# A change to a kernel

A Trainium2 kernel in raw Bass. Each change is traced through the code before it is run; then its result is given, and at the end why.

## The inputs

From the reference program:

~~~python
D_MODEL = 2048
BATCH = 1
SEQ = 256
DEPTH = 1
D_FF = 5632
A_HEADS = 8
A_HEAD_DIM = 128
Q_LORA = 512
KV_LORA = 256
IDX_HEADS = 16
IDX_DIM = 128
TOPK_MAX = 256
Q_BLOCK = 128
B_HEADS = 8
B_HEAD_DIM = 128
CONV_WIDTH = 4
CHUNK = 64
B_WIDTH = B_HEADS * B_HEAD_DIM
D_MIX = A_HEADS * A_HEAD_DIM + B_WIDTH
IN_SPLITS = (Q_LORA, KV_LORA, IDX_DIM, IDX_HEADS, B_WIDTH, B_WIDTH, B_WIDTH, B_WIDTH, B_HEADS, B_HEADS)
D_IN = sum(IN_SPLITS)
DEEPNORM_ALPHA = (2.0 * DEPTH) ** 0.25
DEEPNORM_BETA = (8.0 * DEPTH) ** -0.25
EPS = 1e-6
kernel_name = 'hybrid_dsa_gdn_macaron_block'
~~~

The reference program's inputs, by name, type and shape:

~~~text
x: float32 [1, 256, 2048]
ffn1_w_gate: float32 [1, 2048, 5632]
ffn1_w_up: float32 [1, 2048, 5632]
ffn1_w_down: float32 [1, 5632, 2048]
ln1_g: float32 [1, 2048]
ln1_b: float32 [1, 2048]
w_in: float32 [1, 2048, 5024]
q_norm_g: float32 [1, 512]
kv_norm_g: float32 [1, 256]
w_uq: float32 [1, 512, 8, 128]
w_uk: float32 [1, 8, 128, 256]
w_uv: float32 [1, 8, 256, 128]
w_q_idx: float32 [1, 512, 2048]
k_idx_ln_g: float32 [1, 128]
k_idx_ln_b: float32 [1, 128]
conv_w: float32 [1, 4, 3072]
a_log: float32 [1, 8]
dt_bias: float32 [1, 8]
o_norm_g: float32 [1, 128]
w_out: float32 [1, 2048, 2048]
ln2_g: float32 [1, 2048]
ln2_b: float32 [1, 2048]
ffn2_w_gate: float32 [1, 2048, 5632]
ffn2_w_up: float32 [1, 2048, 5632]
ffn2_w_down: float32 [1, 5632, 2048]
ln3_g: float32 [1, 2048]
ln3_b: float32 [1, 2048]
~~~

## The kernel

This version passes the check below. Parts that the changes do not touch are left out, as marked.

~~~python
from contextlib import ExitStack
import concourse.bass as bass
from concourse import mybir
ALU = mybir.AluOpType
ACT = mybir.ActivationFunctionType
F32 = mybir.dt.float32
F32R = mybir.dt.float32r
I32 = mybir.dt.int32
AX_X = mybir.AxisListType.X
P = 128
BANK = 512
EPS = 1e-6
# ... lines 13 to 29 left out
class Pair:
    def __init__(self, quads, first, second, head, groups):
        self.items, self.raws = [], []
        units = [(u, 0) for u in first] + [(u, 1) for u in second]
        def plain(at_a_time):
            some, units[:at_a_time] = units[:at_a_time], []
            for one in some:
                self.items.append(("unit", *one))
                self.raws.append(one)
        plain(head)
        for n, (a, b) in zip(groups, quads):
            some, units[:n] = units[:n], []
            q = quads.index((a, b))
            self.raws += [(a, 0), (a, 1), some[0], (b, 1), some[1], (b, 0), *some[2:]]
            forms = [("P1", "P5"), ("P7", "P3"), ("P6", "P2"), ("P4",)]
            for k in range(4):
                if k < len(some):
                    self.items.append(("unit", *some[k]))
                self.items += [(form, q, 0) for form in forms[k]]
        self.tail = len(self.items)
        plain(len(units))
        self.quads = quads
    def last(self, *wanted):
        return max(i for i, item in enumerate(self.items) if item in wanted)
    def raw_of(self, i):
        if i >= len(self.items):
            return i - len(self.items) + len(self.raws)
        what, x, c = self.items[i]
        if what == "unit":
            return self.raws.index((x, c))
        a, b = self.quads[x]
        return self.raws.index({"P1": (a, 0), "P7": (a, 1), "P2": (b, 0), "P3": (b, 1)}[what])
    def released_by(self, r):
        return max(i for i, (what, _, _) in enumerate(self.items)
                   if what not in ("P4", "P5", "P6") and self.raw_of(i) == r)
    def bank(self, i):
        what, _, c = self.items[i]
        return {"P2": (0, 0), "P3": (1, 0), "P4": (0, 1)}.get(what, what) if what != "unit" else c
    def touches(self, bank):
        return [i for i in range(len(self.items))
                if self.bank(i) == bank or (isinstance(bank, tuple) and self.bank(i) == bank[0])]
def ring_place(u, units, slots):
    if slots != SPLIT_SLOTS:
        return u % slots
    back = {0: 0, 1: 2, 2: 1}[units % slots]
    middle = max(1, units // 2)
    steps_back = min(max(u - middle, 0), back)
    return (u - 2 * steps_back) % slots
class Stream:
    def __init__(self, phases):
        self.phases = phases
        self.base = []
        self.loads = []
        at, loads = 0, [0] * RAW_SLOTS
        for ph in phases:
            self.base.append(at)
            self.loads.append(list(loads))
            at += ph.iters * ph.units
            for s in range(RAW_SLOTS):
                loads[s] += ph.iters * self.uses(ph, s)
    @staticmethod
    def uses(ph, s):
        return sum(ring_place(u, ph.raws, RAW_SLOTS) == s for u in range(ph.raws))
    def index(self, p, it, u):
        return it * self.phases[p].units + (self.base[p] + u)
    def loaded(self, p, it, u):
        n = self.phases[p].raws
        if u >= n:
            it, u = it + 1, u - n
        s = ring_place(u, n, RAW_SLOTS)
        earlier = sum(ring_place(v, n, RAW_SLOTS) == s for v in range(u))
        return it * (16 * self.uses(self.phases[p], s)) + 16 * (self.loads[p][s] + earlier + 1)
    def freed(self, p, it, u, slots):
        n = self.phases[p].places(slots)
        over = u >= n
        if over:
            it, u = it + 1, u - n
        s = ring_place(u, n, slots)
        same = [v for v in range(u) if ring_place(v, n, slots) == s]
        if same:
            c = same[-1] + 1
        else:
            prev = [v for v in range(n) if ring_place(v, n, slots) == s]
            c = prev[-1] - n + 1 if prev else -n
            if not over:
                if p > 0:
                    m = self.phases[p - 1].places(slots)
                    prev = [v for v in range(m) if ring_place(v, m, slots) == s]
                    before = prev[-1] - m + 1 if prev else -m
                    c = max(c, before) if self.phases[p].iters > 1 else before
                elif isinstance(it, int) and it == 0:
                    return None
        return it * n + (self.base[p] + c)
def hybrid_block(nc, x, x_t, ffn1_w_gate, ffn1_w_up, ffn1_w_down, ln1_g, ln1_b, w_in, q_norm_g, kv_norm_g,
                 w_uq, w_uk, w_uv, w_q_idx, k_idx_ln_g, k_idx_ln_b, conv_w, a_log, dt_bias, o_norm_g,
                 w_out, ln2_g, ln2_b, ffn2_w_gate, ffn2_w_up, ffn2_w_down, ln3_g, ln3_b, out):
    T = x.shape[1] // P
    D = x.shape[2]
    KT = D // P
    FF = ffn1_w_gate.shape[2]
    FT = FF // P
    QR = q_norm_g.shape[1]
    KR = kv_norm_g.shape[1]
    AH, AD = w_uq.shape[2], w_uq.shape[3]
    ID = k_idx_ln_g.shape[1]
    IH = w_q_idx.shape[2] // ID
    BH = a_log.shape[1]
    BD = o_norm_g.shape[1]
    BW = BH * BD
    TAPS = conv_w.shape[1]
    S = T * P
    RT = KR // P
    QT = QR // P
    A_COLS = QR + KR + ID + IH
    Z_COLS = BW + 2 * BH
    CONV_TILES = 3 * BW // P
    A_SCALE = AD ** -0.5
    W_SCALE = IH ** -0.5 * ID ** -0.5
    assert T == 2 and D == 2048 and FT == 44 and AD == P and BD == P and ID == P
    GATE_CHUNKS = FF // BANK
    OUT_CHUNKS = D // BANK
    KU = KT // UNIT_KT
    DOWN_U = FT // UNIT_KT
# ... lines 153 to 159 stand in the diff
    B_ITERS = 3 * BW // BANK
    F1GU, F1DA, F1DB, WA, WZ, WB, WC, WQI, WUQ, WO, F2GU, F2DA, F2DB = range(13)
    QI_CHUNKS, UQ_CHUNKS, QU = IH * ID // BANK, AH * AD // BANK, QT // UNIT_KT
    st = Stream([
        Phase("ffn1 gate and up", GATE_CHUNKS, 2 * KU, BANK),
        Phase("ffn1 down: chunks 0 and 1", 1, len(PAIRS[0].items), BANK, len(PAIRS[0].raws)),
        Phase("ffn1 down: chunks 2 and 3", 1, len(PAIRS[1].items), BANK, len(PAIRS[1].raws)),
        Phase("w_in: latents and index key", 1, A_ITERS * KU, A_W),
        Phase("w_in: end of z, a, b", 1, KU, C_W),
        Phase("w_in: q k v", B_ITERS, KU, BANK),
        Phase("w_in: z", C_ITERS, KU, C_W),
        Phase("w_q_idx", 1, QI_CHUNKS * QU, BANK),
        Phase("w_uq", 1, UQ_CHUNKS * QU, BANK),
        Phase("w_out", OUT_CHUNKS, KU, BANK),
        Phase("ffn2 gate and up", GATE_CHUNKS, 2 * KU, BANK),
        Phase("ffn2 down: chunks 0 and 1", 1, len(PAIRS[0].items), BANK, len(PAIRS[0].raws)),
        Phase("ffn2 down: chunks 2 and 3", 1, len(PAIRS[1].items), BANK, len(PAIRS[1].raws)),
    ])
    n0 = {F1GU: 0, F1DA: 11, F1DB: 12, WA: 13, WZ: 14, WB: 15, WC: 21, WQI: 24, WUQ: 28, WO: 30, F2GU: 34,
          F2DA: 45, F2DB: 46}
    n1 = {F1GU: 0, F1DA: 11, F1DB: 12, WA: 13, F2GU: 14, F2DA: 25, F2DB: 26}
    n0a = {p: n0[p] - 1 for p in (WA, WZ, WB, WC, WQI, WUQ, WO, F2GU)}
    LAST_DOWN = [GATE_CHUNKS + 1, n0a[F2GU] + GATE_CHUNKS + 1]
    assert DOWN_U == 22
    with ExitStack() as ctx:
        base = 16512
        MZ = base + 104 * KB
        def at(name, offset, shape, dt=F32):
            return nc.alloc_sbuf_tensor_at(name, shape, dt, offset=offset)
        def mz(name, kb, shape, dt=F32):
            return at(name, MZ + int(kb * KB), shape, dt)
        raw = at("raw", base, [P, RAW_SLOTS, UNIT_KT, BANK])
        whi = at("whi", base + 32 * KB, [P, SPLIT_SLOTS, UNIT_KT, BANK], F32R)
        wlo = at("wlo", base + 44 * KB, [P, SPLIT_SLOTS, UNIT_KT, BANK], F32R)
        xT = at("xT", base + 56 * KB, [P, KT, 2, S], F32R)
        resid = at("resid", base + 88 * KB, [P, T, D])
        hT = mz("hT", 0, [P, FT, 2, S], F32R)
        edge = mz("edge", 16, [P, EDGES, 2, UNIT_KT, BANK], F32R)
        edge_hi, edge_lo = edge[:, :, 0], edge[:, :, 1]
        gated = mz("gated", 88, [P, T, BANK])
        sumA = at("sumA", base + 56 * KB, [P, 4, QUAD_KT, 2, P], F32R)
        sumB = mz("sumB", 88, [P, 3, UNIT_KT, BANK])
        ln_g = mz("ln_g", 0, [P, D])
        ln_b = mz("ln_b", 8, [P, D])
        qkvT = mz("qkvT", 0, [P, CONV_TILES, S])
        zab = mz("zab", 24, [P, T, Z_COLS])
        lat = mz("lat", 90.5, [P, T, A_COLS])
        xs = mz("xs", 40, [P, 4, S + TAPS - 1])
        up_to = mz("up_to", 45, [P, P])
        later = mz("later", 45.5, [P, P])
        not_ahead = mz("not_ahead", 47, [P, P])
        pair_mask = mz("pair_mask", 47.5, [P, 6, P])
        pair_quarter = mz("pair_quarter", 63.5, [P, 6, P // 2])
        ident_quarter = mz("ident_quarter", 65, [P, P // 2])
        squares_room = mz("squares_room", 66.5, [P, T * 1024])
        th = mz("th", 66.5, [P, 4, S])
        cq_g = mz("cq_g", 82.5, [P, QR])
        ckv_g = mz("ckv_g", 84.5, [P, KR])
        ki_g = mz("ki_g", 85.5, [P, ID])
        ki_b = mz("ki_b", 86, [P, ID])
        cqT = mz("cqT", 90.5, [P, QT, 2, S], F32R)
        ckv = mz("ckv", 58.5, [P, T, KR])
        ckvT = mz("ckvT", 60.5, [P, RT, S])
        kidxT = mz("kidxT", 62.5, [P, S])
        sqs = mz("sqs", 32.5, [P, 2, BANK])
        kb = mz("kb", 36.5, [P, 2, BH // 2, BD])
        kbT = mz("kbT", 40.5, [P, 2, BH // 2, P])
        ktok = mz("ktok", 50.5, [P, T, BH, BD])
        vb = mz("vb", 66.5, [P, T, BH, BD])
        dT = mz("dT", 74.5, [P, T, BH, P])
        aT = mz("aT", 82.5, [P, T, BH, P])
        aiT = mz("aiT", 16, [P, T, BH, P])
        yinv = mz("yinv", 32.5, [P, T, BH, P // 2])
        lev = mz("lev", 36.5, [P, T, BH, P // 2])
        xinv = mz("xinv", 40.5, [P, T, BH, P // 2])
        t1 = mz("t1", 8, [P, T, BH, P // 2])
        thz = mz("thz", 12, [P, 2, BANK])
        yfull = mz("yfull", 74.5, [P, T, BH, P])
        small = mz("small", 98.5, [P, 24, T, BH])
        qidxT = at("qidxT", base + 56 * KB, [P, IH, S])
# ... lines 240 to 295 left out
        sem = Sems()
# ... lines 297 to 335 left out
        def edge_free(slot):
            plan = PAIRS[1]
# ... lines 338 to 340 left out
        def plan_of(p):
            return {F1DA: PAIRS[0], F1DB: PAIRS[1], F2DA: PAIRS[0], F2DB: PAIRS[1]}.get(p)
# ... lines 343 to 410 left out
        def down_exit(pe, f, p):
            plan = plan_of(p)
            n = len(plan.items)
            for half in range(2):
                for i in range(n - EDGES, n):
# ... lines 416 to 419 left out
                    if f == 0 and half == 1 and i >= n - 2:
                        if i == n - 2:
                            pe.wait_ge(sem("formed"), p_free(1, 0))
# ... lines 423 to 471 left out
        def entry_units(pe, e, p):
            def half_unit(v, half):
# ... lines 474 to 481 left out
                elif c == 0 and k == KU - 1:
# ... lines 483 to 617 left out
        def gains_free(f):
            return st.index(DOWN[f][1], 0, 1 + PAIRS[1].last(*(("unit", u, 1) for u in range(KT // 4))))
# ... lines 620 to 655 left out
        def ffn_loads(sp, f, w_gate, w_up, w_down, load_x):
# ... lines 657 to 675 left out
            for pair, p in enumerate(DOWN[f]):
                plan = PAIRS[pair]
                for r, (u, c) in enumerate(plan.raws):
# ... lines 679 to 681 left out
                    elif r < RAW_SLOTS:
                        before = max(v for v in range(len(PAIRS[0].raws)) if v % RAW_SLOTS == s)
                        sp.wait_ge(lo_done, st.index(DOWN[f][0], 0, PAIRS[0].released_by(before) + 1))
# ... lines 685 to 690 left out
        FOLDS = 7
# ... lines 692 to 699 left out
        PAIR_STEPS = [4 * len(plan.quads) + FOLDS for plan in PAIRS]
# ... lines 701 to 706 left out
        def folded(f, pair, n):
            return F_STEPS * f + len(SUM_STEPS) + sum(PAIR_STEPS[:pair]) + 4 * len(PAIRS[pair].quads) + n
        def p_free(f, pair):
            return folded(f, 0, FOLDS) if pair else folded(f - 1, 1, FOLDS) if f else 0
# ... lines 711 to 742 left out
        def ffn_pe(pe, f):
# ... lines 744 to 762 left out
            def form_mm(p, i):
# ... lines 764 to 771 left out
                if name == "P1" and q == 0:
                    wait(pe, sem("formed"), p_free(f, DOWN[f].index(p)))
                    pe.wait_ge(sem("hT_lo"), hT_all)
                if name in SUMS:
                    pe.wait_ge(sem("formed"), summed(f, "S%d low" % (SUMS[name] + 1)))
# ... lines 777 to 815 left out
        def ffn_act(act, f, last):
# ... lines 817 to 837 left out
            def form_hi(p, i):
                name, q, _ = plan_of(p).items[i]
                w_hi, _, s, free = split_place(p, 0, i)
                if name in MADE:
                    act.wait_ge(sem("formed"), made(f, p, name, q))
# ... lines 843 to 847 left out
            def sum_hi(n, k):
                act.wait_ge(sem("formed"), summed(f, ("S1", "S3", "S2", "S4")[n]))
                if n == 0:
                    act.wait_ge(unit_used, st.index(DOWN[f][0], 0, 0))
                act.activation(sumA[:, SUM_ORDER[n], :, 0], sum_raw(k), ACT.Copy).then_inc(sem("sum_act"), 1)
            for p in DOWN[f]:
                plan = plan_of(p)
                more = SPLIT_SLOTS if p == F1DB else 0
                for i in range(LEAD if p == DOWN[f][0] else 0, len(plan.items) + more):
                    if i >= len(plan.items) or plan.items[i][0] == "unit":
                        split_hi(act, p, 0, i)
                    else:
                        form_hi(p, i)
                    if p == DOWN[f][0]:
                        if i == 4:
                            sum_hi(0, 2)
                        if i == 6:
                            hT_act(act, f, GATE_CHUNKS)
                        if i == 8:
                            sum_hi(1, 1)
                            sum_hi(2, 0)
                        if i == 9:
                            sum_hi(3, 2)
                    if i == plan.tail + 3:
                        act.wait_ge(unit_used, st.index(p, 0, plan.tail))
                        act.activation(sumB[:, 0, 0], p_bank("P1"), ACT.Copy).then_inc(sem("sum_act"), 1)
        def resid_add(dve, p, c, scale, in_phase, t):
            cols = bass.ds(c * BANK, BANK)
            if t == 0:
                dve.wait_ge(acc0a_done, c + (n0a[p] + 1))
            else:
                dve.wait_ge(unit_used, st.index(p, c, in_phase))
            dve.scalar_tensor_tensor(out=resid[:, t, cols], in0=acc0[:, t], scalar=scale,
                                     in1=resid[:, t, cols], op0=ALU.mult, op1=ALU.add)\
               .then_inc(acc0_free[t], 1)
        def resid_stats(dve, p, c, t):
            dve.wait_ge(acc0_free[t], c + (n0[p] + 1))
            if isinstance(c, int):
                where = stats[:, t, c]
            else:
                where = stats[:, t, bass.ds(c, 1), :].rearrange("p a s -> p (a s)")
            dve.bn_stats(where, resid[:, t, bass.ds(c * BANK, BANK)]).then_inc(sem("stats"), 1)
        def resid_tile(dve, p, c, scale, in_phase, t):
            resid_add(dve, p, c, scale, in_phase, t)
            resid_stats(dve, p, c, t)
        def into_resid(dve, p, c, scale, in_phase):
            split_lo(dve, p, c, in_phase)
            resid_add(dve, p, c, scale, in_phase, 0)
            split_lo(dve, p, c, in_phase + 1)
            resid_add(dve, p, c, scale, in_phase, 1)
            for t in range(T):
                resid_stats(dve, p, c, t)
        def ffn_dve(dve, f, last):
            def gate_up(c, prev):
                if prev:
                    gate_times_up(dve, f, c)
                elif f > 0:
                    entry_splits_dve(dve, 2, GU[f])
                gate_read = KU + 1 if prev else KU + (3, 5)[f]
                for u in range(LEAD if prev or f == 0 else ENTRY_SPLITS, 2 * KU + LEAD):
                    if not prev and f == 0 and u < HALVED:
                        halved_lo(dve, u)
                    else:
                        split_lo(dve, GU[f], c, u)
                    if not prev and f == 0:
                        entry_dve(dve, u)
                    if u == 6 and prev:
                        hT_dve(dve, f, c)
                    if u == gate_read:
                        dve.wait_ge(sem("tanh_gate"), c + (f * GATE_CHUNKS + 1))
                        for t in range(T):
                            dve.scalar_tensor_tensor(out=gated[:, t], in0=gated[:, t], scalar=1.0, in1=acc0[:, t],
                                                     op0=ALU.add, op1=ALU.mult).then_inc(acc0_free[t], 1)
            gate_up(0, False)
            with dve.Fori(1, GATE_CHUNKS) as c:
                gate_up(c, True)
            def add(p, name, q):
                first = p == DOWN[f][0] and q == 0
                a, b = plan_of(p).quads[q]
                if name == "P5":
# ... lines 928 to 933 stand in the diff
                    dve.tensor_tensor(right, block, right, ALU.subtract).then_inc(sem("formed"), 1)
                if name == "P6":
                    dve.wait_ge(sem("formed"), made(f, p, "P5", q))
                    dve.tensor_tensor(sumB[:, 1], raw_ready(dve, p, b, 1), sumB[:, 0], ALU.subtract)\
                       .then_inc(sem("formed"), 1)
                if name == "P4":
                    left = raw_ready(dve, p, b, 0)
                    dve.wait_ge(sem("formed"), made(f, p, "P6", q))
                    dve.tensor_tensor(sumB[:, 2], left, sumB[:, 1], ALU.subtract).then_inc(sem("formed"), 1)
            def form_lo(p, i):
                w_hi, w_lo, s, _ = split_place(p, 0, i)
                dve.wait_ge(hi_done, st.index(p, 0, i + 1))
                dve.tensor_tensor(w_lo[:, s], form_raw(p, i), w_hi[:, s].bitcast(F32), ALU.subtract)\
                   .then_inc(lo_done, 1)
            def block(kts, t):
                return (hT[:, kts, part, t * P:t * P + P].bitcast(F32) for part in range(2))
            def sum_of(k, hi, lo):
                dve.tensor_tensor(sum_raw(k), hi, lo, ALU.add).then_inc(sem("formed"), 1)
            def sum_made(n, k, a, b, op):
                dve.tensor_tensor(sum_raw(k), sum_raw(a), sum_raw(b), op).then_inc(sem("formed"), 1)
            def sum_lo(n, k):
                dve.wait_ge(sem("sum_act"), sum_act(f, n))
                x = sumA[:, SUM_ORDER[n]]
                dve.tensor_tensor(x[:, :, 1], sum_raw(k), x[:, :, 0].bitcast(F32), ALU.subtract)\
                   .then_inc(sem("formed"), 1)
            def sums(i):
                if i == 2:
                    sum_of(1, *block(A_KT, 1))
                if i == 3:
                    sum_of(2, *block(B_KT, 1))
                    dve.wait_ge(sem("formed"), summed(f, "A22"))
                    sum_made(0, 2, 1, 2, ALU.add)
                if i == 5:
                    sum_lo(0, 2)
                if i == 6:
                    hT_dve(dve, f, GATE_CHUNKS)
                    sum_of(0, *block(A_KT, 0))
                if i == 7:
                    dve.wait_ge(sem("formed"), summed(f, "A11"))
                    sum_made(1, 1, 0, 1, ALU.subtract)
                    sum_made(2, 0, 2, 0, ALU.subtract)
                if i == 8:
                    dve.wait_ge(sem("formed"), summed(f, "S2"))
                    sum_of(2, *block(B_KT, 0))
                    dve.wait_ge(sem("formed"), summed(f, "A12"))
                    sum_made(3, 2, 2, 0, ALU.subtract)
                    sum_lo(1, 1)
                if i == 9:
                    sum_lo(2, 0)
                    sum_lo(3, 2)
            def down_add(pair, c, t):
                p = DOWN[f][pair]
                if (pair, c, t) == (1, 1, 0):
                    dve.wait_ge(acc0a_done, LAST_DOWN[f])
                else:
                    dve.wait_ge(unit_used, st.index(p, 0, plan_of(p).touches((c, t))[-1] + 1))
                if c == 1:
                    dve.wait_ge(sem("formed"), folded(f, pair, FOLDS))
                col = (2 * pair + c) * BANK
                x = resid[:, t, col:col + BANK]
                dve.scalar_tensor_tensor(out=x, in0=(acc0, acc1)[c][:, t], scalar=DOWN_SCALE, in1=x, op0=ALU.mult,
                                         op1=ALU.add).then_inc((acc0_free, acc1_free)[c][t], 1)
            def down_stats(pair, c, t):
                dve.wait_ge((acc0_free, acc1_free)[c][t], (n0, n1)[c][DOWN[f][pair]] + 1)
                dve.wait_ge(sem("formed"), folded(f, pair, 5))
                col = (2 * pair + c) * BANK
                dve.bn_stats(stats[:, t, 2 * pair + c], resid[:, t, col:col + BANK]).then_inc(sem("stats"), 1)
            def fold_resid(pair, c, t, src):
                col = (2 * pair + c) * BANK
                x = resid[:, t, col:col + BANK]
                if c == 0:
                    dve.wait_ge(acc0_free[t], n0[DOWN[f][pair]] + 1)
                dve.scalar_tensor_tensor(out=x, in0=src, scalar=DOWN_SCALE, in1=x, op0=ALU.mult, op1=ALU.add)\
                   .then_inc(sem("formed"), 1)
            def fold(pair, step):
                last, u2 = sumB[:, 0, 0], sumB[:, 0, 1]
                if step == 0:
                    dve.wait_ge(sem("sum_act"), sum_act(f, 4 + pair))
                    fold_resid(pair, 0, 0, last)
                    dve.tensor_tensor(u2, p_bank("P6"), last, ALU.add).then_inc(sem("formed"), 1)
                if step == 1:
                    dve.wait_ge(sem("formed"), folded(f, pair, 2))
                    dve.tensor_tensor(sumB[:, 1], tp[:, 2:4], u2.unsqueeze(1).to_broadcast([P, 2, BANK]), ALU.add)\
                       .then_inc(sem("formed"), 1)
                if step == 2:
                    dve.wait_ge(sem("formed"), folded(f, pair, 3))
                    fold_resid(pair, 1, 0, sumB[:, 1, 0])
                    fold_resid(pair, 0, 1, sumB[:, 1, 1])
                if step == 3:
                    dve.tensor_tensor(last, p_bank("P5"), sumB[:, 1, 1], ALU.add).then_inc(sem("formed"), 1)
                    dve.wait_ge(sem("formed"), folded(f, pair, 6))
# ... lines 1025 to 1065 left out
            for u in range(0 if last else SPLIT_SLOTS):
                split_lo(dve, F1DB, 0, len(PAIRS[1].items) + u)
# ... lines 1068 to 1161 left out
        def mixer_pool(pool):
# ... lines 1163 to 1227 left out
            for lvl in range(1, LEVELS + 1):
                for t in range(T):
                    if lvl == 1:
                        pool.wait_ge(sem("kk_m"), 4 * (t + 1))
                    elif lvl == 2 and t == 0:
# ... lines 1233 to 1530 left out
        def mixer_dve(dve):
# ... lines 1532 to 1705 left out
            for w in range(LATENT_UNITS):
# ... lines 1707 to 1711 left out
                for m in items_behind(w):
# ... lines 1713 to 1721 left out
                    if kind == 1:
# ... lines 1723 to 1726 left out
                        elif lvl == LEVELS:
# ... lines 1728 to 2261 left out
~~~

## The check

Each version is built for the chip and then run in the instruction-level simulator with its race detector on. The run must end, and the outputs must be finite and agree with the reference within bounds. A version can fail by a data race, a semaphore race, a deadlock, NaN or inf, wrong values, a read of memory that it has not written, or a refusal by the build. The simulator fills memory that was never written with NaN and refuses most reads of bytes that still belong to an earlier tile. The race detector takes semaphore waits and drains, with what follows from them, as order. Queue order serves between TensorE's matmuls and transposes, except in the row-tile case below; on another engine it does not order a compute instruction's write after an earlier compute instruction's read, whatever the distance. It also counts as data races, when nothing orders them, two engines on one PSUM bank and 32-partition quadrant, reads included; two matmuls from different row tiles of one tiling mode into one bank and quadrant; and two Pool instructions in which different Q7 cores both read or both write the same 16 partitions, the cores being counted from each operand's start partition. A wait on an engine's compute instruction covers its earlier compute instructions. Most reads of SBUF or PSUM bytes last written under another tensor's name are refused, padding included.

## Change 1, to the kernel above

~~~diff
--- before.py
+++ after.py
@@ -153,7 +153,7 @@
     QUADS = [(4 + q, 8 + q) for q in range(4)]
     QUAD_KT = 8
     ENDS = [*range(4), *range(12, DOWN_U)]
-    PAIRS = [Pair(QUADS[:3], sorted(ENDS + [7, 11]), sorted(ENDS + [7, 11]), 10, (4, 4, 4)),
+    PAIRS = [Pair(QUADS, ENDS, ENDS, 10, (3, 3, 2, 2)),
              Pair(QUADS, ENDS, ENDS, 2, (4, 4, 4, 3))]
     A_ITERS, C_ITERS = 2, 3
     A_W, C_W = A_COLS // A_ITERS, Z_COLS // (C_ITERS + 1)
@@ -928,6 +928,8 @@
                     upper, left = raw_ready(dve, p, a, 1), raw_ready(dve, p, a, 0)
                     if first:
                         dve.wait_ge(sem("formed"), summed(f, "S4 low"))
+                    elif q == 0:
+                        dve.wait_ge(sem("formed"), folded(f, 0, FOLDS))
                     dve.tensor_tensor(sumB[:, 0], upper, left, ALU.subtract).then_inc(sem("formed"), 1)
                 if name == "P7":
                     block, right = raw_ready(dve, p, b, 1), raw_ready(dve, p, a, 1)
~~~

### Trace

1. The diff, hunk by hunk.
- `PAIRS[0]` takes `QUADS` (four quads), `ENDS` in both halves, head 10, groups (3, 3, 2, 2). It was three quads, with units 7 and 11 plain, groups (4, 4, 4). It touches the raw and split rings, the `formed` counts, the banks P1..P7 and `tail`.
- `add`, P5 branch: for q == 0 of the second pair, DVE waits `formed` at `folded(f, 0, FOLDS)` before writing `sumB[:, 0]`.

2. Counts. `ENDS` has 4 + 10 = 14 units, so 28 plain ones. The head takes 10, the groups 10, the tail 8. Raws: 28 + 16 = 44, and before 32 + 12 = 44. Items: 28 + 28 = 56, before 53. Each half covers 14 + 8 = 22 = `DOWN_U` units.

3. Layout. Group 1: 10 u, 11 P1, 12 P5, 13 u, 14 P7, 15 P3, 16 u, 17 P6, 18 P2, 19 P4. Group 2 is 20..29. Group 3: 30 u, 31 P1, 32 P5, 33 u, 34 P7, 35 P3, 36 P6, 37 P2, 38 P4. Group 4 is 39..47 and `tail` is 48. For n = 2, `some[1]` exists and `some[2:]` is empty; raw order is a0, a1, u, b1, u, b0.

4. Split ring: is the wrap still right? With three slots, 53 % 3 and 56 % 3 are both 2, and pair 1 already has 56 places. `freed` and `index` are computed from the phase.

5. Raw ring: 32 KiB over 4 KiB units is eight slots. Can a load wait for a form that needs it? Group 3 raws are 24..29, group 4 is 30..35. Raw 33 (b1) waits for raw 25, released by P7 at item 34, and feeds P7 at 43. Raw 35 waits for raw 27, released by P3 at 35, and feeds P2 at 46. Raw 39 waits for raw 31, released at 43, and feeds item 51; raw 43 waits for item 46 and feeds 55. All releases lie well ahead, so no cycle appears.

6. A release ignores P4, P5 and P6, although their adds read raws. P6's add reads (b, 1), released by P3. P6 now follows P3 by one item in the short groups, against two before, so an add led by item position comes no later relative to that release. The add placement lies in left-out lines.

7. `sumB` reuse. P6 of q+1 overwrites `sumB[:, 1]`, read by P6's `form_lo` of q. Item distance from P6 to the next P5 falls from 6 to 5 (36 to 41). P6's add waits `made(..., "P5", q)`, covering every earlier DVE instruction; that includes item 36 if the add lead is at most 4. The ACT read is covered by `form_lo`'s wait on `hi_done`. `sumB[:, 0]` is protected by P4's wait on P6. The lead itself is not printed.

8. Is hT ready earlier in the order? The head is now 0..3, 12..17 and item 10 is unit 18, k-tiles 36 and 37, chunk 9. That chunk is made at `u == 6` of the last gate iteration; PE has since needed later `lo_done` values, which cover it. Unit 20 (last chunk) is item 16, behind the `hT_all` wait at P1, item 11.

9. Sums: the last is `sum_lo(3, 2)` at i == 9, and `sumA` holds `QUAD_KT` = 8 k-tiles, which covers quad 3 as pair 1 already uses it. `SUM_STEPS` is unaffected; `PAIR_STEPS[0]` becomes 16 + 7 = 23 by formula.

10. Tail: ACT copies P1's bank at `plan.tail + 3` = 51 < 56 after `unit_used` reaches the tail. That covers every form and DVE's reads of `sumB[:, 0]`. The positions of the DVE fold steps are left out; the tail is 8 against 10 before.

11. The new wait. Pair 1's P5 needs raws 2 and 3; raw 3's load waits `lo_done` of pair 0's last item. With a shorter tail, folds may come after that item, so that chain no longer surely orders P5's write behind the fold reads of `last`. The wait at `folded(f, 0, FOLDS)` does. Could it block itself? `made` and `folded` count pair 0's folds before pair 1's steps, so the seven increments precede it on DVE. Its later P6 write of `sumB[:, 1]` inherits the order. PE's P1 waits `p_free`, the same count.

12. Banks: P2, P3 and P4 share accumulator banks through `touches`; `down_add` for (0, 0) waits past item 46, for (0, 1) past 47. The first c = 1 unit is item 23, after P3 at 15, a P3-first order that the old plan also had. `down_exit`'s `p_free(1, 0)` wait points to the second pair, which is unchanged.

13. Weighing: no printed line fails. The riskiest access is pair 1's first write of `sumB[:, 0]`, closed by the added `formed` wait. The unseen fold positions against an eight-item tail leave some doubt. The forecast is a pass.

Verdict before the run: it passes the check (chance of passing: 76 in 100).

### Result

The version passed the check. It also gave the right result on a Trainium2 chip.

## Why change 1 passed

A near version failed with a data race:

~~~text
RaceCondition: Single-core race (core 0)
WRITE(sumB_58) without proper synchronization with prior op READ(sumB_58) which is DVE instruction #332, but this WRITE is only synchronized with DVE instructions through #331.
Prior Instruction I-3411 : DVE TensorScalarPtr wait:S[s_formed]>=34 out=[dt.float32@resid_53_set+2560:[[4096, 128], [1, 512]]] in=[dt.float32@sumB_58_set:[[3072, 128], [1, 512]], 0.21022410381342865, dt.float32@resid_53_set+2560:[[4096, 128], [1, 512]]] op0=AluOpType.mult reverse0=False op1=AluOpType.add reverse1=False apply_transpose=False is_tensor_scalar_addr=False is_scalar_tensor_tensor=True is_tensor_tensor_scan=False negate_second_output=False  update:S[s_formed]++1
[cut]
~~~

From that version to this one:

~~~diff
--- before.py
+++ after.py
@@ -929,4 +929,6 @@
                     if first:
                         dve.wait_ge(sem("formed"), summed(f, "S4 low"))
+                    elif q == 0:
+                        dve.wait_ge(sem("formed"), folded(f, 0, FOLDS))
                     dve.tensor_tensor(sumB[:, 0], upper, left, ALU.subtract).then_inc(sem("formed"), 1)
                 if name == "P7":
~~~

The delicate place is the start of the second down pair. Its first P5 add writes `sumB[:, 0]`, while the last fold of pair 0 reads `last`, which is `sumB[:, 0, 0]`. Both are DVE instructions, and the check's rule is that queue order does not order a write after an earlier read.

The near version lacked only `elif q == 0: dve.wait_ge(sem("formed"), folded(f, 0, FOLDS))`. Its message names the read: a DVE instruction writing `resid` at offset 2560 (t = 1, column 512) from `sumB` at offset 0, waiting `formed` >= 34. That is `folded(0, 0, 6)`: 12 sum steps + 16 + 6. This read makes the count 35, the value the added line waits for. The message cuts off the writer; it is likely this P5.

Without the line, P5's order came from its raws. Raw 3's load waits on `lo_done` of item 55, the last of pair 0. "Only synchronized with DVE instructions through #331" shows that this chain does not cover read #332. In the old plan, with a tail of ten items instead of eight, the last fold likely came before the final low split and was covered; the fold placement is not printed.

P6's write of `sumB[:, 1]` inherits the order through `made(f, p, "P5", q)`.

The trace in hindsight. Step 11 decided it: raw 3's load follows item 55's low split, a shorter tail can leave a fold behind that point, and `folded(f, 0, FOLDS)` closes the gap. The near version's message confirms that such a fold existed. The recounts hold: 44 raws, 56 items, tail at 48, 23 pair steps.

Steps 6, 7 and 10 rested on left-out lines for the add lead and fold positions. The pass settles, for the check, that the shorter P6 to P5 distance of 5 is covered, that the eight-item tail holds the folds, and that the new wait does not block DVE.

To carry over. When a schedule's tail is shortened, check whether the last same-engine reads of a scratch buffer still precede the event through which the next phase's first write is ordered; if not, that write needs a wait that covers the reader (on its own count or a later compute instruction's) or an explicit drain.
